# A change to a kernel

A Trainium2 kernel in Tile. Each change is traced through the code before it is run; then its result is given, and at the end why.

## The inputs

From the reference program:

~~~python
D_MODEL = 1024
BATCH = 1
SEQ = 256
DEPTH = 4
N_MIXERS = 3
N_CONV_LAYERS = (DEPTH + 2) // 3
N_DIL_LAYERS = (DEPTH + 1) // 3
N_RWKV_LAYERS = DEPTH // 3
CONV_WIDTH = 31
DIL_GROUPS = ((128, 1), (512, 4), (2048, 16))
DIL_HEADS = 16
DIL_HEAD_DIM = D_MODEL // DIL_HEADS
REL_BUCKETS = 32
REL_MAX_DIST = 2048
RWKV_HEAD = 64
RWKV_HEADS = D_MODEL // RWKV_HEAD
DECAY_LORA = 64
ICLR_LORA = 64
GATE_LORA = 128
RWKV_GN_EPS = 64e-5
MEM_LEN = 256
XATTN_HEADS = 4
XATTN_HEAD_DIM = D_MODEL // XATTN_HEADS
D_FF = 4 * D_MODEL
DEEPNORM_ALPHA = (2 * DEPTH) ** 0.25
DEEPNORM_BETA = (8 * DEPTH) ** -0.25
LN_EPS = 1e-5
kernel_name = "hybrid_conv_dilattn_rwkv7_deepnorm"
F32 = jnp.float32
~~~

The reference program's inputs, by name, type and shape:

~~~text
x: float32 [1, 256, 1024]
mem: float32 [1, 256, 1024]
rel_bias: float32 [32, 16]
a_w_in: float32 [2, 1024, 2048]
a_b_in: float32 [2, 2048]
a_dw: float32 [2, 31, 1024]
a_dw_b: float32 [2, 1024]
a_ln_g: float32 [2, 1024]
a_ln_b: float32 [2, 1024]
a_w_out: float32 [2, 1024, 1024]
a_b_out: float32 [2, 1024]
b_w_qkv: float32 [1, 1024, 9216]
b_w_out: float32 [1, 1024, 1024]
c_mu: float32 [1, 6, 1024]
c_w_rkv: float32 [1, 3, 1024, 1024]
c_w0: float32 [1, 1024]
c_w1: float32 [1, 1024, 64]
c_w2: float32 [1, 64, 1024]
c_a0: float32 [1, 1024]
c_a1: float32 [1, 1024, 64]
c_a2: float32 [1, 64, 1024]
c_g1: float32 [1, 1024, 128]
c_g2: float32 [1, 128, 1024]
c_k_k: float32 [1, 1024]
c_k_a: float32 [1, 1024]
c_r_k: float32 [1, 16, 64]
c_lnx_g: float32 [1, 1024]
c_lnx_b: float32 [1, 1024]
c_w_out: float32 [1, 1024, 1024]
x_w_q: float32 [4, 1024, 1024]
x_w_kv: float32 [4, 1024, 2048]
x_w_out: float32 [4, 1024, 1024]
m_w1: float32 [4, 1024, 4096]
m_w2: float32 [4, 4096, 1024]
ln_g: float32 [4, 3, 1024]
ln_b: float32 [4, 3, 1024]
~~~

## The kernel

This version passes the check below. Parts that the changes do not touch are left out, as marked.

~~~python
import math
from contextlib import ExitStack
import numpy as np
import concourse.bass as bass
import concourse.tile as tile
from concourse import mybir
from concourse._compat import with_exitstack
F32 = mybir.dt.float32
F32R = mybir.dt.float32r
I32 = mybir.dt.int32
AF = mybir.ActivationFunctionType
OP = mybir.AluOpType
AX = mybir.AxisListType
PSUM = bass.MemoryType.PSUM
P = 128
D = 1024
S = 256
KC = D // P
NT = S // P
DEPTH = 4
CW = 31
TAPS_PE = ((0, 0, 0, 8), (0, 10, 14, 14))
TAPS_SB = ((0, 0, 0, 0), (0, 0, 1, 1))
XH = 4
XE = 256
DFF = 4096
ALPHA = (2 * DEPTH) ** 0.25
LN_EPS = 1e-5
DIL = ((128, 1), (512, 4), (2048, 16))
DH = 16
DE = D // DH
BUCKETS = 32
REL_MAX = 2048
TW = 384
BIG = 1e30
RN = 64
GN_EPS = 64e-5
C0 = math.exp(-0.5)
def bcast(ap, n=P):
    return bass.AP(tensor=ap.tensor, offset=ap.offset, ap=[[0, n]] + [list(x) for x in ap.ap])
class Trunk:
    def __init__(self, ctx, tc, t):
        self.tc, self.nc, self.t = tc, tc.nc, t
        pool = lambda name, bufs, **kw: ctx.enter_context(tc.tile_pool(name=name, bufs=bufs, **kw))
        self.cst = pool("cst", 1)
        self.wp = pool("wp", 9)
        self.sb = pool("sb", 1)
        self.sm = pool("sm", 3)
        self.ps = pool("ps", 1, space=PSUM)
        self.dr = pool("dr", 1, space=bass.MemoryType.DRAM)
        nc = self.nc
        self.lo_eng = nc.vector
        ident = self.cst.tile([P, P], F32, name="ident")
        nc.gpsimd.memset(ident, 0.0)
        nc.gpsimd.affine_select(out=ident, in_=ident, compare_op=OP.not_equal, fill=1.0, base=0,
                                pattern=[[-1, P]], channel_multiplier=1)
        self.ident = ident
        ones = self.cst.tile([P, P], F32, name="ones")
        nc.vector.memset(ones, 1.0)
        self.ones = ones
        onesr = self.cst.tile([1, P], F32R, name="onesr")
        nc.scalar.copy(out=onesr, in_=ones[:1, :])
        self.onesr = onesr
        self.x = [self.cst.tile([P, D], F32, name=f"x{i}") for i in range(NT)]
        self.n = 0
    def A(self):
        return self.ps.tile([P, 512], F32, name="psA", tag="A", bufs=4)
    def B(self):
        return self.ps.tile([P, 512], F32, name="psB", tag="B", bufs=2)
    def T(self):
        return self.ps.tile([P, 512], F32, name="psT", tag="T", bufs=2)
    def g2(self, dt=F32):
        return self.sb.tile([P, 512], dt, name="g2", tag="g2", bufs=9)
    def xt(self):
        h = self.sb.tile([P, KC, S], F32R, name="xth", tag="xth", bufs=2)
        l = self.sb.tile([P, KC, S], F32R, name="xtl", tag="xtl", bufs=2)
        return h, l
    def chunk(self, src, shape, rows=P):
        nc = self.nc
        f = self.wp.tile([P, 1024], F32, name="ws", bufs=3)
        h = self.wp.tile([P, 1024], F32R, name="wh")
        l = self.wp.tile([P, 1024], F32R, name="wl")
        view = lambda a: a if shape is None else a.rearrange("p (a b) -> p a b", a=shape[0])
        nc.sync.dma_start(view(f)[:rows], src)
        nc.scalar.copy(out=h[:rows], in_=f[:rows])
        self.lo_eng.tensor_tensor(l[:rows], f[:rows], h.bitcast(F32)[:rows], op=OP.subtract)
        return view(h), view(l)
    def rows(self, w, k):
        return self.chunk(w[k * P:(k + 1) * P, :], None)
    def colunit(self, w, c0):
        return [self.chunk(w[q * 512:(q + 1) * 512, c0:c0 + 256].rearrange("(k p) n -> p k n", p=P), (4, 256))
                for q in range(2)]
    def split(self, hi, lo, src):
        self.nc.scalar.copy(out=hi, in_=src)
        self.nc.vector.tensor_tensor(lo, src, hi.bitcast(F32), op=OP.subtract)
    def gemm_tok(self, xt, t, ws, ps, k0=0, first=True, last=True):
        nc = self.nc
        xh, xl = xt
        n = len(ws)
        for k in range(n):
            hi, lo = ws[k]
            a, b = xh[:, k0 + k, t * P:(t + 1) * P], xl[:, k0 + k, t * P:(t + 1) * P]
            for i, (l, r) in enumerate(((a, hi), (a, lo), (b, hi))):
                for j in range(len(ps)):
                    nc.tensor.matmul(ps[j], l, r[:, j * 512:(j + 1) * 512],
                                     start=first and k == 0 and i == 0, stop=last and k == n - 1 and i == 2)
    def gemm_feat(self, xt, unit, ps):
        nc = self.nc
        xh, xl = xt
        for c in range(2):
            for k in range(KC):
                hi, lo = unit[k // 4]
                a, b = hi[:, k % 4, c * P:(c + 1) * P], lo[:, k % 4, c * P:(c + 1) * P]
                for i, (l, r) in enumerate(((a, xh[:, k, :]), (a, xl[:, k, :]), (b, xh[:, k, :]))):
                    nc.tensor.matmul(ps[:, c * S:(c + 1) * S], l, r, start=k == 0 and i == 0,
                                     stop=k == KC - 1 and i == 2)
    def gemm_unit(self, xt, unit, ps):
        nc = self.nc
        xh, xl = xt
        for m in range(2):
            for k in range(KC):
                hi, lo = unit[k // 4]
                a, b = xh[:, k, m * P:(m + 1) * P], xl[:, k, m * P:(m + 1) * P]
                for i, (l, r) in enumerate(((a, hi), (a, lo), (b, hi))):
                    nc.tensor.matmul(ps[:, m * 256:(m + 1) * 256], l, r[:, k % 4, :],
                                     start=k == 0 and i == 0, stop=k == KC - 1 and i == 2)
    def transpose4(self, src4):
        pt = self.T()
        for i, b in enumerate(src4):
            self.pe_last = self.nc.tensor.transpose(pt[:, i * P:(i + 1) * P], b, self.ident).ins
        return pt
    def to_xt(self, xt, src, t):
        xh, xl = xt
        for q in range(2):
            pt = self.transpose4([src[:, (4 * q + i) * P:(4 * q + i + 1) * P] for i in range(4)])
            self.split(xh[:, 4 * q:4 * q + 4, t * P:(t + 1) * P], xl[:, 4 * q:4 * q + 4, t * P:(t + 1) * P],
                       pt.rearrange("p (a b) -> p a b", a=4))
    def rsqrt(self, out, var, eps, n, pool=None):
        v = self.nc.vector
        pool = pool or self.sm
        a = pool.tile([P, n], F32, name="rs_a", tag=f"rs_a{n}")
        i = pool.tile([P, n], I32, name="rs_i", tag=f"rs_i{n}")
        s = pool.tile([P, n], F32, name="rs_s", tag=f"rs_s{n}")
# ... lines 144 to 147 left out
        for _ in range(3):
# ... lines 149 to 151 left out
    def load_gb(self, layer, which):
        g = self.sb.tile([P, D], F32, name="lng", tag="lng", bufs=1)
        b = self.sb.tile([P, D], F32, name="lnb", tag="lnb", bufs=1)
        self.nc.sync.dma_start(g, bcast(self.t["ln_g"][layer, which]))
        self.nc.sync.dma_start(b, bcast(self.t["ln_b"][layer, which]))
        return g, b
    def norm(self, t, ps, gb, xt):
        nc, v, x = self.nc, self.nc.vector, self.x[t]
        g, b = gb
        st = self.sm.tile([P, 2, 6], F32, name="bnst", tag="bnst")
        mv = self.sm.tile([P, 2], F32, name="bnmv", tag="bnmv")
        rs = self.sm.tile([P, 1], F32, name="bnrs", tag="bnrs")
# ... lines 164 to 173 left out
        if xt is not None:
            self.to_xt(xt, x, t)
    def project(self, oxt, w, gb, xt, pre=None):
        ws = [self.rows(w, k) for k in range(KC)]
        for t in range(NT):
            ps = [self.A(), self.A()]
            if pre is not None:
                pre(ps)
            self.gemm_tok(oxt, t, ws, ps, first=pre is None)
            self.norm(t, ps, gb, xt)
    def mem_t(self, pool=None, spare=False):
        if spare:
            mt = (self.sb.tile([P, KC, S], F32R, name="mth", tag="kt", bufs=2),
                  self.sb.tile([P, KC, S], F32R, name="mtl", tag="vt", bufs=2))
        elif pool is None:
            mt = self.xt()
        else:
            mt = pool.tile([P, KC, S], F32R, name="mth"), pool.tile([P, KC, S], F32R, name="mtl")
        for m in range(NT):
            mm = self.sb.tile([P, D], F32, name="memrow", tag="lng", bufs=1)
# ... lines 194 to 196 left out
    def kv_alloc(self):
        kt = self.sb.tile([P, KC, S], F32, name="kt", tag="kt", bufs=2)
        vt = self.sb.tile([P, NT, D], F32, name="vt", tag="vt", bufs=2)
        return kt, vt
    def kv_unit(self, layer, kv, u, mt):
        kt, vt = kv
        unit = self.colunit(self.t["x_w_kv"][layer], u * 256)
        ps = self.B()
        if u < 4:
            self.gemm_feat(mt, unit, ps)
            self.nc.scalar.copy(out=kt[:, 2 * u:2 * u + 2, :], in_=ps.rearrange("p (a b) -> p a b", a=2))
        else:
            self.gemm_unit(mt, unit, ps)
            self.nc.scalar.copy(out=vt[:, :, (u - 4) * 256:(u - 3) * 256], in_=ps.rearrange("p (a b) -> p a b", a=2))
    def xattn(self, layer, kv, xt, xt_out):
        nc, v, t_ = self.nc, self.nc.vector, self.t
        kt, vt = kv
        gb = self.load_gb(layer, 1)
        ws = [self.rows(t_["x_w_q"][layer], k) for k in range(KC)]
        sc = XE ** -0.5
        oxt = self.xt()
        for t in range(NT):
# ... lines 219 to 228 left out
            for j in range(2):
# ... lines 230 to 234 left out
                mx = self.sm.tile([P, 2], F32, name="mx", tag="mx")
                den = self.sm.tile([P, 2], F32, name="den", tag="den")
# ... lines 237 to 258 left out
    def mlp(self, layer, xt, xt_out):
# ... lines 260 to 262 left out
        mp = ctx.enter_context(self.tc.tile_pool(name="mp", bufs=2))
        acc = [[self.A(), self.A()] for _ in range(NT)]
        w1, w2 = t_["m_w1"][layer], t_["m_w2"][layer]
        NB = DFF // D
        for b in range(NB):
            ws = [self.rows(w1[:, b * D:(b + 1) * D], k) for k in range(KC)]
            hts = []
            for t in range(NT):
                ht = mp.tile([P, KC, P], F32R, name="hth"), \
                    mp.tile([P, KC, P], F32R, name="htl")
# ... lines 273 to 288 left out
    def conv_cols(self, j, cp):
        nc, t_ = self.nc, self.t
        cols = cp.tile([P, 3, P], F32, name="ccols", tag="ccols", bufs=1)
        pt = self.T()
        dw = t_["a_dw"][j].rearrange("w (c p) -> (w c) p", p=P)
        for q in range(3):
            raw = cp.tile([P, P], F32, name="craw", tag="craw", bufs=1)
# ... lines 296 to 308 left out
    def conv(self, layer, j, xt, xt_out, fill):
# ... lines 310 to 312 left out
        cp = ctx.enter_context(self.tc.tile_pool(name="cp", bufs=1))
        dwc, oth = self.conv_cols(j, cp)
        w = t_["a_w_in"][j]
        LP = CW - 1
        xtok = [cp.tile([P, D], F32, name=f"cxtok{t}") for t in range(NT)]
        st = [cp.tile([P, 4, 6], F32, name=f"cst{t}") for t in range(NT)]
        def glu(u):
# ... lines 320 to 329 left out
            hp = cp.tile([P, 2, LP + S], F32, name="chp", tag="chp", bufs=4)
# ... lines 331 to 335 left out
        def taps_off(u, hp):
            n = TAPS_PE[j][u]
            acc = self.A() if n or not TAPS_SB[j][u] else None
            for c in range(2):
# ... lines 340 to 343 left out
                for k in range(n):
                    m = cp.tile([P, S], F32, name="cprod", bufs=3)
# ... lines 346 to 348 left out
            return acc
        def taps(u, hp, acc):
            ac = self.g2()
            for c in range(2):
# ... lines 353 to 379 left out
        with self.tc.issue_after(self.pe_last):
            for f in fill[-2:]:
                f()
        oxt = self.xt()
        for t in range(NT):
            mv = self.sm.tile([P, 2], F32, name="cmv", tag="bnmv")
            rs = self.sm.tile([P, 1], F32, name="crs", tag="bnrs")
# ... lines 387 to 390 left out
            for q in range(2):
                pt = self.transpose4([xtok[t][:, (4 * q + i) * P:(4 * q + i + 1) * P] for i in range(4)])
                y = self.g2()
                for i in range(4):
                    nc.scalar.activation(y[:, i * P:(i + 1) * P], pt[:, i * P:(i + 1) * P], AF.Silu,
                                         scale=oth(24 + 4 * q + i), bias=oth(32 + 4 * q + i))
                self.split(oxt[0][:, 4 * q:4 * q + 4, t * P:(t + 1) * P], oxt[1][:, 4 * q:4 * q + 4, t * P:(t + 1) * P],
                           y.rearrange("p (a b) -> p a b", a=4))
        self.lo_eng = v
        boh, bol = self.chunk(t_["a_b_out"][j:j + 1, :], None, rows=1)
        def pre(ps):
            for i, r in enumerate((boh[:1], bol[:1])):
                for n in range(2):
                    nc.tensor.matmul(ps[n], self.onesr, r[:, n * 512:(n + 1) * 512], start=i == 0, stop=False)
        self.project(oxt, t_["a_w_out"][j], gb, xt_out, pre=pre)
        ctx.close()
    def dil_table(self, pool):
        nc, t_ = self.nc, self.t
        G = len(DIL)
        rb = pool.tile([BUCKETS + 1, DH], F32, name="relb", bufs=1)
        nc.vector.memset(rb, 1.0)
        nc.sync.dma_start(rb[:BUCKETS, :], t_["rel_bias"])
        oh = self.sb.tile([P, G, TW], F32, name="onehot", tag="kt", bufs=2)
        nc.sync.dma_start(oh[:BUCKETS + 1], t_["rel_onehot"])
        tab = self.dr.tile([G, DH, TW], F32, name="reltab")
        for g in range(G):
            ps = self.T()
            nc.tensor.matmul(ps[:DH, :TW], rb, oh[:BUCKETS + 1, g, :], start=True, stop=True)
            sb = self.g2()
            nc.scalar.copy(out=sb[:DH, :TW], in_=ps[:DH, :TW])
            nc.sync.dma_start(tab[g], sb[:DH, :TW])
        return tab
    def dilated(self, layer, j, xt, xt_out):
        nc, v, t_ = self.nc, self.nc.vector, self.t
        G = len(DIL)
        gb = self.load_gb(layer, 0)
        ctx = ExitStack()
        dp = ctx.enter_context(self.tc.tile_pool(name="dp", bufs=1))
        tab = self.dil_table(dp)
        w = t_["b_w_qkv"][j]
        hks = self.sb.tile([P, 2, 4, S], F32, name="hks", tag="kt", bufs=2)
        sbs = self.sb.tile([P, 2, 1024], F32, name="sbs", tag="vt", bufs=2)
        qkv = {}
        oxt = self.xt()
        def unit(hq, g, c):
            u = self.colunit(w, (g * 3 + c) * D + hq * 256)
            ps = self.B()
            o = dp.tile([P, 2, S], F32, name="qkv", bufs=10)
            pv = ps.rearrange("p (a b) -> p a b", a=2)
            if c < 2:
                self.gemm_feat(xt, u, ps)
                if c == 0:
                    nc.scalar.mul(out=o, in_=pv, mul=DE ** -0.5)
                else:
                    nc.scalar.copy(out=o, in_=pv)
            else:
                self.gemm_unit(xt, u, ps)
                nc.scalar.copy(out=o, in_=pv)
            qkv[hq, g, c] = o
        def rev(hk, g0, n, top, w_):
            a = hk[:, g0:g0 + n, top:top + 1]
            return bass.AP(tensor=a.tensor, offset=a.offset,
                           ap=[list(a.ap[0]), [S, n], [-1, w_]])
        def softmax(sv, parts, n):
            mx = None
            o = 0
            for ps, bi, k in parts:
                m2 = self.sm.tile([P, 1], F32, name="dmx", tag="dmx", bufs=4)
                v.tensor_tensor_reduce(out=sv[:, o:o + k], in0=ps, in1=bi, scale=1.0,
                                       scalar=-3e38 if mx is None else mx, op0=OP.add, op1=OP.max, accum_out=m2)
                mx, o = m2, o + k
            den = self.sm.tile([P, 1], F32, name="dden", tag="dden", bufs=4)
            nm = self.sm.tile([P, 1], F32, name="dnm", tag="dnm", bufs=4)
            v.tensor_scalar(nm, mx, -1.0, None, op0=OP.mult)
            nc.scalar.activation(sv[:, :n], sv[:, :n], AF.Exp, bias=nm, accum_out=den)
            v.reciprocal(den, den)
            v.tensor_scalar(sv[:, :n], sv[:, :n], den, None, op0=OP.mult)
        def head(hq, hl):
            h = hq * 4 + hl
            cb, ro = hl // 2, DE * (hl % 2)
            q, k, vv = ([qkv[hq, g, c] for g in range(G)] for c in range(3))
            hk = hks[:, h % 2]
            nc.sync.dma_start(hk[:, :G, :], bass.AP(tensor=tab.tensor, offset=tab.offset + h * TW,
                                                    ap=[[1, P], [DH * TW, G], [1, S]]))
            s1 = [self.A(), self.A()]
            s0 = self.B()
            for g in range(G):
                nc.tensor.matmul(s1[g // 2][:, (g % 2) * S:(g % 2 + 1) * S], q[g][ro:ro + DE, cb, P:], k[g][ro:ro + DE, cb, :],
                                 start=True, stop=True)
            for g in range(G):
                nc.tensor.matmul(s0[:, g * P:(g + 1) * P], q[g][ro:ro + DE, cb, :P], k[g][ro:ro + DE, cb, :P],
                                 start=True, stop=True)
            p1 = sbs[:, h % 2, :G * S]
            p0 = self.g2()
            softmax(p1, [(s1[0], rev(hk, 0, 2, S - 1, S), 2 * S), (s1[1][:, :S], rev(hk, 2, 1, S - 1, S), S)], G * S)
            softmax(p0, [(s0[:, :G * P], rev(hk, 0, G, P - 1, P), G * P)], G * P)
            pts = []
            for g in range(G):
                tp = self.T()
                for i, b in enumerate((p0[:, g * P:(g + 1) * P], p1[:, g * S:g * S + P], p1[:, g * S + P:(g + 1) * S])):
                    nc.tensor.transpose(tp[:, i * P:(i + 1) * P], b, self.ident)
                pt = self.g2()
                (nc.scalar.copy if g % 2 else v.tensor_copy)(out=pt[:, :3 * P], in_=tp[:, :3 * P])
                pts.append(pt)
            op = self.B()
            for g in range(G):
                nc.tensor.matmul(op[ro:ro + DE, :S], vv[g][:, 0, hl * DE:(hl + 1) * DE], pts[g][:, :S],
                                 start=g == 0, stop=False)
                nc.tensor.matmul(op[ro:ro + DE, P:S], vv[g][:, 1, hl * DE:(hl + 1) * DE], pts[g][:, S:S + P],
                                 start=False, stop=g == G - 1)
            c = 2 * hq + cb
            self.split(oxt[0][ro:ro + DE, c, :], oxt[1][ro:ro + DE, c, :], op[ro:ro + DE, :S])
        units = [(hq, g, c) for hq in range(4) for g in range(G) for c in range(3)]
        for u in units[:9]:
            unit(*u)
        for hq in range(4):
            nxt = units[9 * (hq + 1):9 * (hq + 2)]
            for hl in range(4):
                head(hq, hl)
                for u in nxt[(0, 0, 1, 1)[hl]:(0, 1, 1, 9)[hl]]:
                    unit(*u)
        self.project(oxt, t_["b_w_out"][j], gb, xt_out)
        ctx.close()
    def slab(self, i, shape, dt=F32, name="slab"):
        f = self.wp.tile([P, 1024], dt, name=name, tag=("wh", "wl")[i])
        names = "abcd"[:len(shape)]
        return f.rearrange(f"p ({' '.join(names)}) -> p {' '.join(names)}", **dict(zip(names, shape)))
    def rwkv(self, layer, j, xt, xt_out):
        nc, v, t_ = self.nc, self.nc.vector, self.t
        NH = 4
        HN = RN
        top = ExitStack()
        rp = top.enter_context(self.tc.tile_pool(name="rp", bufs=1))
        raw = self.g2()
        for i, nm in enumerate(("c_k_k", "c_k_a", "c_w0", "c_a0")):
            nc.sync.dma_start(raw[8 * i:8 * i + 8, :P], t_[nm][j].rearrange("(c p) -> c p", p=P))
        nc.sync.dma_start(raw[32:40, :P], t_["c_r_k"][j].rearrange("(c h) n -> c (h n)", c=KC))
        nc.sync.dma_start(raw[40:88, :P], t_["c_mu"][j].rearrange("m (c p) -> (m c) p", p=P))
        cps = self.T()
        nc.tensor.transpose(cps[:, :88], raw[:88, :P], self.ident[:88, :88])
        cols = rp.tile([P, 96], F32, name="rcols")
# ... lines 532 to 535 left out
        msk = rp.tile([P, 2, P], F32, name="rmsk")
# ... lines 537 to 539 left out
        sel = rp.tile([P, 2, NH], F32, name="rsel")
        nc.sync.dma_start(sel, t_["rwkv_sel"])
        L1 = self.slab(0, (KC, P), name="rl1")
        G1 = self.slab(0, (KC, P), name="rg1")
        nc.sync.dma_start(L1[:, :, :64], t_["c_w1"][j].rearrange("(k p) n -> p k n", p=P))
        nc.sync.dma_start(L1[:, :, 64:], t_["c_a1"][j].rearrange("(k p) n -> p k n", p=P))
# ... lines 546 to 551 left out
        XF = [self.slab(1, (4, S), name="rxf") for _ in range(2)]
        XX = [self.slab(1, (4, S), name="rxx") for _ in range(2)]
        for c in range(KC):
            f, d = XF[c // 4][:, c % 4, :], XX[c // 4][:, c % 4, :]
            v.tensor_tensor(f, xt[0].bitcast(F32)[:, c, :], xt[1].bitcast(F32)[:, c, :], op=OP.add)
            v.tensor_tensor(d[:, 1:], f[:, :S - 1], f[:, 1:], op=OP.subtract)
            v.tensor_scalar(d[:, :1], f[:, :1], -1.0, None, op0=OP.mult)
        def mix(m, c):
            o = self.g2()[:, :S]
            v.scalar_tensor_tensor(o, XX[c // 4][:, c % 4, :], col(MU + m, c), XF[c // 4][:, c % 4, :],
                                   op0=OP.mult, op1=OP.add)
            return o
        XK, XR = self.xt(), self.xt()
        XV = (self.sb.tile([P, KC, S], F32R, name="xvh", tag="kt", bufs=2),
              self.sb.tile([P, KC, S], F32R, name="xvl", tag="vt", bufs=2))
        def mixes(m, dst):
            for c in range(KC):
                self.split(dst[0][:, c, :], dst[1][:, c, :], mix(m, c))
        mixes(1, XK)
        lps = self.B()
        gps = self.B()
        for c in range(KC):
            nc.tensor.matmul(lps[:64, :S], L1[:, c, :64], mix(3, c), start=c == 0, stop=c == KC - 1)
        H = rp.tile([P, S], F32, name="rH")
        nc.scalar.activation(H[:64, :], lps[:64, :S], AF.Tanh)
        aps = self.T()
        for c in range(KC):
            nc.tensor.matmul(aps[64:, :S], L1[:, c, 64:], mix(4, c), start=c == 0, stop=c == KC - 1)
        nc.scalar.copy(out=H[64:, :], in_=aps[64:, :S])
        for c in range(KC):
            nc.tensor.matmul(gps[:, :S], G1[:, c, :], mix(5, c), start=c == 0, stop=c == KC - 1)
        hg = rp.tile([P, S], F32, name="rhg")
        nc.scalar.activation(hg, gps[:, :S], AF.Sigmoid)
# ... lines 585 to 587 left out
        ysb = [self.sb.tile([P, D], F32, name=f"rys{i}", tag=("lng", "lnb")[i], bufs=1) for i in range(NT)]
        q_ = {}
        v3 = lambda a: a.rearrange("p (a b) -> p a b", b=P)
        def unit(hq):
            st = q_[hq] = {}
            c0 = 2 * hq
            uk = self.colunit(w[1], hq * 256)
            psk = self.B()
            self.gemm_feat(XK, uk, psk)
            psw, psa = self.T(), self.T()
            sg, a = self.g2(), self.g2()
            for c in range(2):
                o = slice(c * S, (c + 1) * S)
                f = slice((c0 + c) * P, (c0 + c + 1) * P)
                nc.tensor.matmul(psw[:, o], L2[:64, f], H[:64, :], start=True, stop=True)
                nc.tensor.matmul(psa[:, o], L2[64:, f], H[64:, :], start=True, stop=True)
                nc.scalar.activation(sg[:, o], psw[:, o], AF.Sigmoid, bias=col(W0c, c0 + c))
                nc.scalar.activation(a[:, o], psa[:, o], AF.Sigmoid, bias=col(A0c, c0 + c))
            cs = rp.tile([P, 4, P + 1], F32, name="rcs", bufs=1)
            nc.gpsimd.memset(cs[:, :, :1], 0.0)
            for i in range(4):
                v.tensor_tensor_scan(cs[:, i, 1:], self.ones, sg[:, i * P:(i + 1) * P], 0.0, OP.mult, OP.add)
            cr = self.sm.tile([P, 2, 4], F32, name="rcr", tag="rcr")
            v.tensor_scalar(cr[:, 0, :], cs[:, :, 64], C0, None, op0=OP.mult)
            v.tensor_scalar(cr[:, 1, :], cs[:, :, 64], -C0, None, op0=OP.mult)
            ep = rp.tile([P, 4, P + 1], F32, name="rep", bufs=1)
            em = rp.tile([P, 4, P + 1], F32, name="rem", bufs=1)
# ... lines 615 to 617 left out
            ssc = self.sm.tile([P, 2], F32, name="rssc", tag="rssc")
            for c in range(2):
                v.tensor_tensor(ssc[:, c:c + 1], ep[:, 2 * c, P:], em[:, 2 * c + 1, :1], op=OP.mult)
            kk, sq, k2 = self.g2(), self.g2(), self.g2()
            for c in range(2):
                o = slice(c * S, (c + 1) * S)
                nc.scalar.activation(kk[:, o], psk[:, o], AF.Identity, scale=col(KKc, c0 + c))
                nc.scalar.activation(sq[:, o], psk[:, o], AF.Square, scale=col(KKc, c0 + c))
                v.tensor_scalar(k2[:, o], a[:, o], col(KAc, c0 + c), col(KA1, c0 + c), op0=OP.mult, op1=OP.add)
            v.tensor_tensor(k2, k2, psk, op=OP.mult)
            AR = self.slab(0, (4, 2, P), name="rar")
            BK = self.slab(1, (2, 4, P), name="rbk")
            v.tensor_tensor(a, a, kk, op=OP.mult)
            v.tensor_tensor(BK[:, 0], v3(a), em[:, :, 1:], op=OP.mult)
            v.tensor_tensor(BK[:, 1], v3(k2), em[:, :, 1:], op=OP.mult)
            v.scalar_tensor_tensor(AR[:, :, 0, :], v3(kk), -1.0, ep[:, :, :P], op0=OP.mult, op1=OP.mult)
            ur = self.colunit(w[0], hq * 256)
            psr = self.B()
            self.gemm_feat(XR, ur, psr)
            v.tensor_tensor(AR[:, :, 1, :], v3(psr), ep[:, :, 1:], op=OP.mult)
            rk = self.g2()
            for c in range(2):
                o = slice(c * S, (c + 1) * S)
                v.scalar_tensor_tensor(rk[:, o], psr[:, o], col(RKc, c0 + c), k2[:, o], op0=OP.mult, op1=OP.mult)
            pss = self.T()
            for i, src in enumerate((sq, rk)):
                for t in range(NT):
                    for c in range(2):
                        nc.tensor.matmul(pss[:, (2 * i + t) * NH:(2 * i + t + 1) * NH],
                                         src[:, (2 * c + t) * P:(2 * c + t + 1) * P], sel[:, c, :],
                                         start=c == 0, stop=c == 1)
            rb = rp.tile([P, 16], F32, name="rrb", bufs=2)
            v.tensor_scalar(rb[:, :8], pss[:, :8], 1e-24, None, op0=OP.max)
            v.reciprocal(rb[:, :8], rb[:, :8])
            v.tensor_copy(rb[:, 8:], pss[:, 8:16])
            uv = self.colunit(w[2], hq * 256)
            psv = self.B()
            self.gemm_unit(XV, uv, psv)
            vv = rp.tile([P, NT, 256], F32, name="rvv", bufs=2)
            nc.scalar.copy(out=vv, in_=psv.rearrange("p (a b) -> p a b", a=2))
            ptk = self.transpose4([BK[:, i, 2 * c, :] for i in range(2) for c in range(2)])
            tok = rp.tile([P, 2, 256], F32, name="rtok", bufs=1)
            v.tensor_tensor(tok[:, 0].rearrange("p (h n) -> p h n", n=HN),
                            ptk[:, :256].rearrange("p (h n) -> p h n", n=HN),
                            rb[:, :NH].unsqueeze(2).to_broadcast([P, NH, HN]), op=OP.mult)
            nc.scalar.copy(out=tok[:, 1], in_=ptk[:, 256:])
            st.update(AR=AR, BK=BK, rb=rb, vv=vv, tok=tok, ssc=ssc)
        def solve(hq, t):
            st = q_[hq]
            AR, BK, rb = st["AR"], st["BK"], st["rb"]
            W = self.sb.tile([P, NH, 2, 2, P], F32, name="rW", tag=("kt", "vt")[t], bufs=2)
            nc.gpsimd.memset(W[64:, :, :, :, :64].rearrange("p a b c d -> p (a b c) d"), 0.0)
            for hl in range(NH):
                c, ro = hl // 2, HN * (hl % 2)
                i = 2 * c + t
                ps = self.A().rearrange("p (a b c) -> p a b c", a=2, b=2)
                for b in range(2):
                    nc.tensor.matmul(ps[:, b, :, 64:], BK[ro:ro + HN, b, i, :], AR[ro:ro + HN, i, :, 64:],
                                     start=True, stop=True)
                    nc.tensor.matmul(ps[:64, b, :, :64], BK[ro:ro + HN, b, i, :64], AR[ro:ro + HN, i, :, :64],
                                     start=True, stop=True)
                for p, f in ((P, slice(64, P)), (64, slice(0, 64))):
                    v.scalar_tensor_tensor(W[:p, hl, 0, :, f], ps[:p, 0, :, f], rb[:p, t * NH + hl:t * NH + hl + 1],
                                           msk[:p, :2, f], op0=OP.mult, op1=OP.mult)
                    v.tensor_tensor(W[:p, hl, 1, :, f], ps[:p, 1, :, f], msk[:p, :2, f], op=OP.mult)
            LT = W[:, :, 0, 0, :]
            Z = v3(self.g2())
            hb = lambda m: lmk[:, None, m - 2, :].to_broadcast([P, NH, P])
            v.tensor_tensor(Z, LT, hb(2), op=OP.mult)
            v.tensor_tensor(Z, Z, self.ident[:, None, :].to_broadcast([P, NH, P]), op=OP.add)
            X = v3(self.g2())
            nc.scalar.copy(out=X, in_=v3(self.transpose4([Z[:, h, :] for h in range(NH)])))
            for m in range(3, 9):
                yp = v3(self.A())
                for h in range(NH):
                    nc.tensor.matmul(yp[:, h, :], LT[:, h, :], X[:, h, :], start=True, stop=True)
                Y = v3(self.g2())
                v.tensor_tensor(Y, yp, hb(m), op=OP.mult)
                dp = v3(self.A())
                if m == 8:
                    for h in range(NH):
                        nc.tensor.matmul(dp[:, h, :], Y[:, h, :], Z[:, h, :], start=True, stop=True)
                    v.tensor_tensor(Z, Z, dp, op=OP.add)
                    break
                for h in range(NH):
                    nc.tensor.matmul(dp[:, h, :], Z[:, h, :], Y[:, h, :], start=True, stop=True)
                v.tensor_tensor(X, X, dp, op=OP.add)
                nc.scalar.copy(out=Z, in_=v3(self.transpose4([X[:, h, :] for h in range(NH)])))
            st["W", t], st["Z", t] = W, Z
        def apply(hq, t):
            st = q_[hq]
            AR, vv, tok, rb = st["AR"], st["vv"], st["tok"], st["rb"]
            W, Z = st["W", t], st["Z", t]
            lg = rp.tile([P, 2, 256], F32, name="rlnx", bufs=1)
            for i, nm in enumerate(("c_lnx_g", "c_lnx_b")):
                nc.sync.dma_start(lg[:, i], bcast(t_[nm][j, hq * 256:(hq + 1) * 256]))
            h4 = lambda a: a.rearrange("p (h n) -> p h n", n=HN)
            ru = self.A()
            rs = self.g2()
            V = h4(vv[:, t])
            S1 = st.get("S1")
            rows = lambda hl: slice(HN * (hl % 2), HN * (hl % 2) + HN)
            def acc(out, terms, first=True, more=False):
                for n, (l, r) in enumerate(terms):
                    nc.tensor.matmul(out, l, r, start=first and n == 0, stop=not more and n == len(terms) - 1)
            def with_state(out, ar, terms):
                for c in range(2):
                    for hl in (2 * c, 2 * c + 1):
                        acc(out[:, hl * HN:(hl + 1) * HN], terms(hl), first=t == 0 or hl == 2 * c, more=t == 1)
                    if t:
                        nc.tensor.matmul(out[:, c * P:(c + 1) * P], AR[:, 2 * c + t, ar, :], S1[:, c, :],
                                         start=False, stop=True)
            R, U = h4(ru[:, :256]), h4(ru[:, 256:])
            Rs, Us = h4(rs[:, :256]), h4(rs[:, 256:])
            with_state(ru[:, :256], 0, lambda hl: [(W[:, hl, 1, 0, :], V[:, hl, :])])
            nc.scalar.copy(out=Rs, in_=R)
            for hl in range(NH):
                acc(U[:, hl, :], [(Z[:, hl, :], Rs[:, hl, :])])
            nc.scalar.copy(out=Us, in_=U)
            yg = self.A()
            Y = h4(yg[:, :256])
            with_state(yg[:, :256], 1, lambda hl: [(W[:, hl, 1, 1, :], V[:, hl, :]), (W[:, hl, 0, 1, :], Us[:, hl, :])])
            if t == 0:
                sp = self.T()[:, :2 * HN].rearrange("p (c n) -> p c n", c=2)
                for hl in range(NH):
                    f = slice(hl * HN, (hl + 1) * HN)
                    acc(sp[rows(hl), hl // 2, :], [(tok[:, 1, f], V[:, hl, :]), (tok[:, 0, f], Us[:, hl, :])])
                S1 = st["S1"] = rp.tile([P, 2, P], F32, name="rS1", bufs=2)
                nc.gpsimd.memset(S1, 0.0)
                for hl in range(NH):
                    c, r = hl // 2, rows(hl)
                    v.tensor_scalar(S1[r, c, r], sp[r, c, :], st["ssc"][r, c:c + 1], None, op0=OP.mult)
            gp = self.B()
            nc.tensor.matmul(gp[:, :256], hg[:, t * P:(t + 1) * P], G2[:, hq * 256:(hq + 1) * 256], start=True, stop=True)
            s4 = self.sm.tile([P, NH], F32, name="rs4", tag="rs4")
            r4 = self.sm.tile([P, NH], F32, name="rr4", tag="rr4")
# ... lines 754 to 765 left out
            v.tensor_tensor(h4(t2), V, bc(rb[:, 8 + t * NH:8 + (t + 1) * NH]), op=OP.mult)
            v.tensor_tensor(yc, yc, t2, op=OP.add)
            v.tensor_tensor(ysb[t][:, hq * 256:(hq + 1) * 256], yc, gp[:, :256], op=OP.mult)
        unit(0)
        for hq in range(4):
            for t in range(NT):
                solve(hq, t)
            if hq < 3:
                unit(hq + 1)
            for t in range(NT):
                apply(hq, t)
        oxt = self.xt()
        for t in range(NT):
            self.to_xt(oxt, ysb[t], t)
        gb = self.load_gb(layer, 0)
        self.project(oxt, t_["c_w_out"][j], gb, xt_out)
        top.close()
def buckets(d):
    n = np.maximum(d, 0)
    ex = BUCKETS // 2
    nf = np.maximum(n, 1).astype(np.float32)
    large = ex + (np.log(nf / np.float32(ex)) / np.float32(math.log(REL_MAX / ex)) * (BUCKETS - ex)).astype(np.int32)
    return np.where(n < ex, n, np.minimum(large, BUCKETS - 1))
def consts():
    oh = np.zeros((BUCKETS + 1, len(DIL), TW), np.float32)
    d = np.arange(TW) - (P - 1)
    b = buckets(d)
    for g, (win, dil) in enumerate(DIL):
        ok = (d >= 0) & (d <= win) & (d % dil == 0)
        oh[b[ok], g, np.nonzero(ok)[0]] = 1.0
# ... lines 796 to 810 left out
def tile_trunk(ctx: ExitStack, tc: tile.TileContext, t: dict, out: bass.AP, stop: int = 99, layers=tuple(range(DEPTH))):
    nc = tc.nc
    k = Trunk(ctx, tc, t)
    for i in range(NT):
        nc.sync.dma_start(k.x[i], t["x"][0, i * P:(i + 1) * P, :])
    xt = k.xt()
    for i in range(NT):
        k.to_xt(xt, k.x[i], i)
    n = 0
    kv = {}
    done = False
    fill = []
    def memory(ls, spare):
        mt = k.mem_t(spare=spare)
        for l in ls:
            kv[l] = k.kv_alloc()
        return [lambda l=l, u=u: k.kv_unit(l, kv[l], u, mt) for l in ls for u in range(8)]
    for layer in layers:
        if layer % 3 == 0 and not fill:
            fill = memory((0, 1) if layer == 0 else (layer,), layer > 0)
        for part in ("mix", "xattn", "mlp"):
            if n >= stop:
# ... lines 833 to 843 left out
            elif part == "xattn":
                if layer not in kv:
                    with tc.tile_pool(name="kvp", bufs=1) as kvp:
# ... lines 847 to 861 left out
_INS = ["x", "mem", "rel_bias", "a_w_in", "a_b_in", "a_dw", "a_dw_b", "a_ln_g", "a_ln_b", "a_w_out", "a_b_out",
# ... lines 863 to 865 left out
_OUTS = [((1, S, D), "float32")]
def kernel(**inputs):
# ... lines 868 to 873 left out
    for name, a in data.items():
        a = np.ascontiguousarray(a)
        arrays[f"in_{name}_dram"] = a
        t[name] = nc.dram_tensor(f"in_{name}_dram", a.shape, mybir.dt.from_np(a.dtype), kind="ExternalInput").ap()
    outs = [nc.dram_tensor(f"out_{i}_dram", shape, mybir.dt.from_np(np.dtype(dtype)), kind="ExternalOutput").ap()
# ... lines 879 to 885 left out
~~~

## The check

Each version is built for the chip and then run in the instruction-level simulator with its race detector on. The run must end, and the outputs must be finite and agree with the reference within bounds. A version can fail by a data race, a semaphore race, a deadlock, NaN or inf, wrong values, a read of memory that it has not written, or a refusal by the build. The simulator fills memory that was never written with NaN and refuses most reads of bytes that still belong to an earlier tile. Tile gives a tile its slot at its first write; tiles of one tag take their slots in the order in which the code first writes them, while other ready work may be reordered; a deadlock over slots is found when the kernel is built.

## Change 1, to the kernel above

~~~diff
--- before.py
+++ after.py
@@ -38,6 +38,14 @@
 C0 = math.exp(-0.5)
 def bcast(ap, n=P):
     return bass.AP(tensor=ap.tensor, offset=ap.offset, ap=[[0, n]] + [list(x) for x in ap.ap])
+def weave(work):
+    work = list(work)
+    while work:
+        for g in list(work):
+            try:
+                next(g)
+            except StopIteration:
+                work.remove(g)
 class Trunk:
     def __init__(self, ctx, tc, t):
         self.tc, self.nc, self.t = tc, tc.nc, t
@@ -594,6 +602,7 @@
             uk = self.colunit(w[1], hq * 256)
             psk = self.B()
             self.gemm_feat(XK, uk, psk)
+            yield
             psw, psa = self.T(), self.T()
             sg, a = self.g2(), self.g2()
             for c in range(2):
@@ -607,6 +616,7 @@
             nc.gpsimd.memset(cs[:, :, :1], 0.0)
             for i in range(4):
                 v.tensor_tensor_scan(cs[:, i, 1:], self.ones, sg[:, i * P:(i + 1) * P], 0.0, OP.mult, OP.add)
+            yield
             cr = self.sm.tile([P, 2, 4], F32, name="rcr", tag="rcr")
             v.tensor_scalar(cr[:, 0, :], cs[:, :, 64], C0, None, op0=OP.mult)
             v.tensor_scalar(cr[:, 1, :], cs[:, :, 64], -C0, None, op0=OP.mult)
@@ -618,6 +628,7 @@
             ssc = self.sm.tile([P, 2], F32, name="rssc", tag="rssc")
             for c in range(2):
                 v.tensor_tensor(ssc[:, c:c + 1], ep[:, 2 * c, P:], em[:, 2 * c + 1, :1], op=OP.mult)
+            yield
             kk, sq, k2 = self.g2(), self.g2(), self.g2()
             for c in range(2):
                 o = slice(c * S, (c + 1) * S)
@@ -631,10 +642,12 @@
             v.tensor_tensor(BK[:, 0], v3(a), em[:, :, 1:], op=OP.mult)
             v.tensor_tensor(BK[:, 1], v3(k2), em[:, :, 1:], op=OP.mult)
             v.scalar_tensor_tensor(AR[:, :, 0, :], v3(kk), -1.0, ep[:, :, :P], op0=OP.mult, op1=OP.mult)
+            yield
             ur = self.colunit(w[0], hq * 256)
             psr = self.B()
             self.gemm_feat(XR, ur, psr)
             v.tensor_tensor(AR[:, :, 1, :], v3(psr), ep[:, :, 1:], op=OP.mult)
+            yield
             rk = self.g2()
             for c in range(2):
                 o = slice(c * S, (c + 1) * S)
@@ -650,11 +663,13 @@
             v.tensor_scalar(rb[:, :8], pss[:, :8], 1e-24, None, op0=OP.max)
             v.reciprocal(rb[:, :8], rb[:, :8])
             v.tensor_copy(rb[:, 8:], pss[:, 8:16])
+            yield
             uv = self.colunit(w[2], hq * 256)
             psv = self.B()
             self.gemm_unit(XV, uv, psv)
             vv = rp.tile([P, NT, 256], F32, name="rvv", bufs=2)
             nc.scalar.copy(out=vv, in_=psv.rearrange("p (a b) -> p a b", a=2))
+            yield
             ptk = self.transpose4([BK[:, i, 2 * c, :] for i in range(2) for c in range(2)])
             tok = rp.tile([P, 2, 256], F32, name="rtok", bufs=1)
             v.tensor_tensor(tok[:, 0].rearrange("p (h n) -> p h n", n=HN),
@@ -680,19 +695,23 @@
                     v.scalar_tensor_tensor(W[:p, hl, 0, :, f], ps[:p, 0, :, f], rb[:p, t * NH + hl:t * NH + hl + 1],
                                            msk[:p, :2, f], op0=OP.mult, op1=OP.mult)
                     v.tensor_tensor(W[:p, hl, 1, :, f], ps[:p, 1, :, f], msk[:p, :2, f], op=OP.mult)
+                yield
             LT = W[:, :, 0, 0, :]
             Z = v3(self.g2())
             hb = lambda m: lmk[:, None, m - 2, :].to_broadcast([P, NH, P])
             v.tensor_tensor(Z, LT, hb(2), op=OP.mult)
             v.tensor_tensor(Z, Z, self.ident[:, None, :].to_broadcast([P, NH, P]), op=OP.add)
+            yield
             X = v3(self.g2())
             nc.scalar.copy(out=X, in_=v3(self.transpose4([Z[:, h, :] for h in range(NH)])))
             for m in range(3, 9):
+                yield
                 yp = v3(self.A())
                 for h in range(NH):
                     nc.tensor.matmul(yp[:, h, :], LT[:, h, :], X[:, h, :], start=True, stop=True)
                 Y = v3(self.g2())
                 v.tensor_tensor(Y, yp, hb(m), op=OP.mult)
+                yield
                 dp = v3(self.A())
                 if m == 8:
                     for h in range(NH):
@@ -702,6 +721,7 @@
                 for h in range(NH):
                     nc.tensor.matmul(dp[:, h, :], Z[:, h, :], Y[:, h, :], start=True, stop=True)
                 v.tensor_tensor(X, X, dp, op=OP.add)
+                yield
                 nc.scalar.copy(out=Z, in_=v3(self.transpose4([X[:, h, :] for h in range(NH)])))
             st["W", t], st["Z", t] = W, Z
         def apply(hq, t):
@@ -731,9 +751,11 @@
             Rs, Us = h4(rs[:, :256]), h4(rs[:, 256:])
             with_state(ru[:, :256], 0, lambda hl: [(W[:, hl, 1, 0, :], V[:, hl, :])])
             nc.scalar.copy(out=Rs, in_=R)
+            yield
             for hl in range(NH):
                 acc(U[:, hl, :], [(Z[:, hl, :], Rs[:, hl, :])])
             nc.scalar.copy(out=Us, in_=U)
+            yield
             yg = self.A()
             Y = h4(yg[:, :256])
             with_state(yg[:, :256], 1, lambda hl: [(W[:, hl, 1, 1, :], V[:, hl, :]), (W[:, hl, 0, 1, :], Us[:, hl, :])])
@@ -747,6 +769,7 @@
                 for hl in range(NH):
                     c, r = hl // 2, rows(hl)
                     v.tensor_scalar(S1[r, c, r], sp[r, c, :], st["ssc"][r, c:c + 1], None, op0=OP.mult)
+            yield
             gp = self.B()
             nc.tensor.matmul(gp[:, :256], hg[:, t * P:(t + 1) * P], G2[:, hq * 256:(hq + 1) * 256], start=True, stop=True)
             s4 = self.sm.tile([P, NH], F32, name="rs4", tag="rs4")
@@ -766,14 +789,19 @@
             v.tensor_tensor(h4(t2), V, bc(rb[:, 8 + t * NH:8 + (t + 1) * NH]), op=OP.mult)
             v.tensor_tensor(yc, yc, t2, op=OP.add)
             v.tensor_tensor(ysb[t][:, hq * 256:(hq + 1) * 256], yc, gp[:, :256], op=OP.mult)
-        unit(0)
-        for hq in range(4):
+        def both(hq):
             for t in range(NT):
-                solve(hq, t)
+                yield from apply(hq, t)
+        weave([unit(0)])
+        for hq in range(5):
+            work = []
+            if hq < 4:
+                work += [solve(hq, 0), solve(hq, 1)]
+            if hq > 0:
+                work.append(both(hq - 1))
             if hq < 3:
-                unit(hq + 1)
-            for t in range(NT):
-                apply(hq, t)
+                work.append(unit(hq + 1))
+            weave(work)
         oxt = self.xt()
         for t in range(NT):
             self.to_xt(oxt, ysb[t], t)
~~~

### Trace

1. The diff, hunk by hunk.
- `weave(work)` is a new Python helper that advances each generator one segment per pass, in list order, and drops the finished ones.
- `unit`: seven `yield`s are added. Tags touched between them are B, T, g2, ws, wh/wl, rcs, rep, rem, rcr, rssc, rrb, rvv and rtok.
- `solve`: yields come after each `hl` trip, after Z, at the head of each `m` trip, after Y, and before the Z copy. Tags are A, T, g2 and kt/vt (W).
- `apply`: yields come after `Rs`, after `Us`, and before `gp`. Tags are A, g2, T, B, rlnx, rS1 and small tiles.
- Driver: `both(hq)` runs apply(hq,0) then apply(hq,1). Round hq weaves solve(hq,0), solve(hq,1), both(hq-1), unit(hq+1), for hq 0 to 4. Previously solve(hq), unit(hq+1) and apply(hq) all preceded solve(hq+1).

2. Does every generator run, and are names set before use? `unit(0)` is woven alone, so `q_[0]` is filled before `solve(0,t)` starts, because `st = q_[hq]` executes only on the first `next`. In round 1, `both(0)` reads `st["W",0]` and `st["Z",0]`, set when solve(0) ended in round 0. `unit(1)` also ended in round 0, so `q_[1]["AR"]` exists. `S1` is set by apply(0) before apply(1), since `both` is sequential. The list copy in `weave` makes removal safe. Python names close.

3. Operands and engines. No instruction is added or altered; only trace order moves. PSUM reads stay on Vector and Scalar, and gpsimd memsets stay on SBUF. Tile derives dependences from the traced order, so data orderings follow each tile. The question left is slots.

4. Round 0: solve(0,0), solve(0,1), unit(1). Could g2 (9 slots) jam? Unit(1) takes sg and a in pass 2, and sg is free after the scans. It takes kk, sq, k2 in pass 4; a and kk end in that pass with BK and AR. Z0 and Z1 come in pass 5, X0 and X1 in pass 6, and rk in pass 6. Live then: sq, k2, Z0, Z1, X0, X1, rk, which is seven. In pass 7 two Ys join only after `pss` and `rb` can free sq, k2 and rk. Nine is not exceeded with a dependence on a later g2 tile.

Unit(1)'s `tok` has one buffer and waits for apply(0), holding `ptk` in one T slot. The other T slot still serves solve's transposes and apply's `sp`, because each of those drains by itself. Round 0 closes.

5. W slots. `W` uses `tag=("kt", "vt")[t], bufs=2`. `XV` also sits there: `name="xvh", tag="kt", bufs=2` and `name="xvl", tag="vt", bufs=2`. `self.gemm_unit(XV, uv, psv)` reads XV in every unit, the last in unit(3), traced in round 2. Thus in round 1 XV still holds one kt slot and one vt slot: unit(2) and unit(3) have yet to read it.

W is 4·2·2·128·4 bytes = 8 KiB per partition, and xvh is 8·256·4 = 8 KiB, so one W fills one slot. W(0,0) holds the remaining kt slot and W(0,1) the remaining vt slot. W(1,0) therefore needs W(0,0) released, and W(1,1) needs W(0,1) released.

6. When are those released? The last read of W(0,0) is in apply(0,0): `with_state(yg[:, :256], 1, ...)`, with `W[:, hl, 1, 1, :]` and `W[:, hl, 0, 1, :]`. W(0,1) is last read by the same line in apply(0,1). In the earlier order both came before the `nc.gpsimd.memset(W[64:...` of solve(1). Now they are traced after it.

That alone is only a wait: other ready work may be reordered past the blocked memset. Does anything in apply(0,0) sit behind solve(1) on a shared tag?

7. Tag A has four slots, with first writes in code order. Round 1, pass by pass:
- Pass 1: solve(1,0) hl=0 takes A#1, solve(1,1) hl=0 takes A#2, apply(0,0) `ru` takes A#3.
- Pass 2: solve(1,0) hl=1 takes A#4; solve(1,1) hl=1 asks for A#5. apply(0,0) does U inside `ru`, with no new A.
- Pass 3: hl=2 asks for A#6 and A#7; then apply(0,0) asks for `yg = self.A()`, A#8.

8. What frees A#1? Its matmuls read only BK and AR, so they run and the slot is taken. Its readers are `v.scalar_tensor_tensor(W[:p, hl, 0, :, f], ps...` and `v.tensor_tensor(W[:p, hl, 1, :, f], ps...`, both of which write W(1,0), which has no slot. So A#1 and A#4 stay held until W(0,0) is released. A#2 likewise stays held until W(0,1) is released.

`ru` is A#3: R needs W(0,0) and V, U needs Z(0,0) and Rs, all available; after `nc.scalar.copy(out=Us, in_=U)` it is free. That slot goes to A#5, next in order, whose readers write W(1,1), also blocked.

9. State now: A#1, A#2, A#4, A#5 fill the four slots, all waiting for W(1,0) or W(1,1). A#6 and A#7 have no slot, and `yg`, A#8, comes behind them in tag order. W(0,0) is released only after the matmuls into `yg`. So W(1,0) waits for W(0,0)'s release, that waits for `yg`, `yg` waits for A slots, and those wait for W(1,0). The cycle is closed.

10. Could a way out exist? Could XV be released early? No: unit(2)'s `uv` block is in pass 7 of round 1, and unit(3) reads XV again in round 2. Could Vector drain `ps` without W? No: no other reader of `ps` is printed in solve. Could A hold more? `bufs=4` is stated in `A()`. Could `yg` be written before A#6? The stated slot rule keeps one tag's first writes in code order. The left-out lines of apply (754 to 765) and unit (615 to 617) come after the `yg` write or lie outside these tags' order, so they cannot free a slot for this cycle.

11. Other places, briefly. `rb` and `vv` have two buffers: unit(2) in round 1 asks for a third while apply(0) still reads the first. `ssc` has three buffers. These only wait on apply(0), as `tok` does, and apply(0) is already stuck. No race follows, because Tile's waits cover reuse.

12. Forecast: the cycle in round 1 between the single free kt/vt slot for W and the four A banks does not depend on schedule, since tag order fixes it. It is met when slots are assigned during the build, before any value is computed. The forecast is a deadlock.

Verdict before the run: it deadlocks (chance of passing: 4 in 100).

### Result

The version deadlocked.

~~~text
DeadlockException: Deadlock detected!
Tile rS1_12367 (needed by I-12368, InstMemset from kernel.py::768) is waiting for a slot of tag 'rS1' (without tag= or offset=, a tile's tag is its name) of pool 'rp' (bufs=2); all of that tag's slots are held by rS1_11032, rS1_11739.
Tile rlnx_11106 (needed by I-11107, InstDMACopy from kernel.py::733) is waiting for a slot of tag 'rlnx' (without tag= or offset=, a tile's tag is its name) of pool 'rp' (bufs=1); all of that tag's slots are held by rlnx_10884.
Tile rW_10862 (needed by I-10863, InstMemset from kernel.py::684) is waiting for a slot of tag 'kt' of pool 'sb' (bufs=2); all of that tag's slots are held by rW_10290, xvh_9850.
Tile rW_10873 (needed by I-10874, InstMemset from kernel.py::684) is waiting for a slot of tag 'vt' of pool 'sb' (bufs=2); all of that tag's slots are held by rW_10301, xvl_9851.
Tile ws_11302 (needed by I-11305, InstDMACopy from kernel.py::92) is waiting for a slot of tag 'ws' (without tag= or offset=, a tile's tag is its name) of pool 'wp' (bufs=3); all of that tag's slots are held by ws_11145, ws_11151, ws_11296.
Tile psA_10996 (needed by I-10997, InstMatmult from kernel.py::690) is waiting for a slot of tag 'A' of pool 'ps' (bufs=4); all of that tag's slots are held by psA_10864, psA_10875, psA_10955, psA_10964.
If the tiles on a line above must be live at the same time, raise bufs= for their tag or give some of them another tag.
  line 908, in kernel: with tile.TileContext(nc) as tc:
~~~

## Trying a fix

Step 9 found it. The kt line has rW_10862 waiting while rW_10290 and xvh_9850 hold both slots; the vt line matches. psA_10864, psA_10875, psA_10955 and psA_10964 are the undrained A tiles. The repair tried here traces each W after the old W's last read.

~~~diff
--- before.py
+++ after.py
@@ -599,4 +599,6 @@
         def unit(hq):
             st = q_[hq] = {}
+            while hq > 1 and ("done", NT - 1) not in q_[hq - 2]:
+                yield
             c0 = 2 * hq
             uk = self.colunit(w[1], hq * 256)
@@ -680,4 +682,6 @@
         def solve(hq, t):
             st = q_[hq]
+            while hq and ("done", t) not in q_[hq - 1]:
+                yield
             AR, BK, rb = st["AR"], st["BK"], st["rb"]
             W = self.sb.tile([P, NH, 2, 2, P], F32, name="rW", tag=("kt", "vt")[t], bufs=2)
@@ -793,4 +797,5 @@
             for t in range(NT):
                 yield from apply(hq, t)
+                q_[hq]["done", t] = True
         weave([unit(0)])
         for hq in range(5):
~~~

Each solve now starts after the apply that last reads its W slot, so no A tile waits on an unread W. The unit gate keeps `rb` and `vv` within two live buffers. Counted over the woven passes, g2 stays at about seven of nine. `tok` still waits for a later apply and `ptk` keeps one T slot, but the other T slot serves everything between. No space is added. Left-out lines of apply remain the main risk. Chance of passing: 85 in 100.

The patched version passed the check.

The run shows that the two gates together remove the deadlock: each `solve` is traced behind the `apply` that last reads its W slot. The patched version was not run on a chip. The weave stays, but `solve(hq, 0)` is no longer woven with `apply(hq - 1, 0)`, and `solve(hq, 1)` is no longer woven with either apply of `hq - 1`. The gate in `unit` adds order beyond that cycle and gives up the overlap of `unit(hq + 1)` with both applies of `hq - 1`. No run tested it alone, so its need is not proven.

## Why change 1 failed

The rule that decides the case comes from the check's statement: tiles of one tag are first written in the order in which the code writes them. Ready work may pass a blocked write, but `yg` may not pass the earlier A tiles. Before the change both applies of `hq` stood ahead of `solve(hq + 1, t)`, so W's last reads were traced before its slot was wanted again.

On a chip. The build stops while the instructions are being ordered, so no program exists and nothing reaches a chip.

The trace in hindsight. Steps 5 to 9 hold and decided the case. The message bears out step 8: four A tiles are held, the next score tile waits, and `ru` is not among the holders. W and `xvh` recount to 8 KiB each.

Step 4's g2 count is of round 0 alone, in which no apply runs, and it could not cover the left-out lines of unit. The message names no g2 wait, but it does name waits on `ws`, `rlnx` and `rS1` that the trace did not count. Step 11 counts `ssc` among the tiles that wait on apply(0), which is false: its tag has three buffers, and unit(2) asks for the third. Step 11 also named waits on a third `rb` and `vv`. These are not shown to be a second fault; the patched version avoids them with its gate in `unit`, and no run shows whether they would have mattered.

To carry over. When generators interleave a later stage before the earlier stage's last reads, list for each shared tag the tiles first written ahead of those reads. Check whether any of their readers waits for a slot that the earlier stage still holds.
